# A change to a kernel

A Trainium2 kernel in raw Bass. Each change is traced through the code before it is run; then its result is given, and at the end why.

## The inputs

From the reference program:

~~~python
D_MODEL = 1024
BATCH = 1
SEQ = 512
DEPTH = 1
CTX_LEN = 256
GRID_W = 64
N_MIXERS = 2
EPS = 1e-6
N_MOD = 6
HG_EXPAND = 128
HG_HEADS = D_MODEL // HG_EXPAND
HG_DV = D_MODEL // HG_HEADS
HG_CHUNK = 64
N_HG_PROJ = 5
POOL_WINDOWS = (2, 4, 8, 16)
POOL_GROUPS = len(POOL_WINDOWS)
POOL_GDIM = D_MODEL // POOL_GROUPS
N_EXPERTS = 16
N_EXPERT_GROUPS = 4
EXPERTS_PER_GROUP = N_EXPERTS // N_EXPERT_GROUPS
TOP_K = 2
D_EXPERT = 256
DEPTH_2 = 2
CHUNK = 64
N_CONV_LAYERS = (DEPTH_2 + 1) // 2
N_GDN_LAYERS = DEPTH_2 // 2
CONV_WIDTH = 3
GDN_HEADS = 8
GDN_HEAD_DIM = D_MODEL // GDN_HEADS
GDN_QK_DIM = GDN_HEADS * GDN_HEAD_DIM
GDN_V_DIM = GDN_HEADS * GDN_HEAD_DIM
GDN_CONV_WIDTH = 4
GDN_IN_DIM = 2 * GDN_QK_DIM + 2 * GDN_V_DIM + 2 * GDN_HEADS
N_GROUPS = 8
EXPERTS_PER_GROUP_2 = 8
N_EXPERTS_2 = N_GROUPS * EXPERTS_PER_GROUP_2
D_EXPERT_2 = D_MODEL // 4
D_SHARED = D_MODEL // 2
MOE_BLOCK = 128
NORM_EPS = 1e-6
_drawn_inputs = setup_inputs
def setup_inputs(seed=0):
    out = dict(first_inputs(seed))
    for name, value in second_inputs(seed + 1).items():
        if name != "x":
            out[name + "_2"] = value
    return out
def setup_inputs(seed=0):
    import zlib
    import numpy as np
    out = dict(_drawn_inputs(seed))
    spreads = {}
    factors = {'ctx': 27.267,
     'c_ctx': 6.793,
     'hg_lb_bwd': 2.975,
     'gdn_norm_w_2': 14.11,
     'moe_group_b_2': 5.052,
     'moe_expert_b_2': 5.57,
     'hg_lb_fwd': 4.157}
    for name, (base, spread) in spreads.items():
        noise = np.random.default_rng([zlib.crc32(name.encode()), seed]).standard_normal(out[name].shape)
        drawn = base * np.exp(spread * noise) if base else spread * noise
        out[name] = __import__('jax').numpy.asarray(drawn.astype(out[name].dtype))
    for name, factor in factors.items():
        out[name] = (out[name] * factor).astype(out[name].dtype)
    return out
~~~

## The kernel

This version passes the check below. Parts that the changes do not touch are left out, as marked.

~~~python
F = 1024
NTOK = 512
NCTX = 256
EPS = 1e-6
def program(nc, I, out, dump=None, trace=None):
    import concourse.bass as bass
    from concourse import mybir
    from contextlib import ExitStack
    f32 = mybir.dt.float32
    i32 = mybir.dt.int32
    ACT = mybir.ActivationFunctionType
    ALU = mybir.AluOpType
    AX = mybir.AxisListType.X
    PH = ['start']
    ctx = ExitStack()
    ctx.__enter__()
    def sb(name, shape, dt=f32):
        return ctx.enter_context(nc.sbuf_tensor(name, shape, dt))
    def sem(name):
        return ctx.enter_context(nc.semaphore(name))
    class Queue:
        def __init__(self, name, chained):
            self.sem, self.n, self.ops, self.chained, self.first = sem(name), 0, [], chained, []
            self.outer = []
        def put(self, fn, waits=(), mark=True):
            waits = list(waits) + self.first
            self.first = []
# ... lines 28 to 34 stand in the diff
                self.n += 1
                self.ops[-1][2] = (self.sem, 1)
            return (self.sem, self.n)
        def begin(self):
            self.last()
            self.outer.append((self.ops, self.n))
            self.ops = []
        def end(self, over):
            self.last()
            outer, before = self.outer.pop()
            made = [(self.sem, before, self.n - before)] if self.n > before else []
            def dmas(ops):
# ... lines 47 to 54 stand in the diff
    PEQ, VEQ, ACQ, GPQ = Queue("s_pe", False), Queue("s_ve", True), Queue("s_ac", True), Queue("s_gp", True)
    SPQ = Queue("s_sp", False)
    QS = (SPQ, PEQ, VEQ, GPQ, ACQ)
    class Dma:
        def __init__(self, name, queue, n, once=False):
            self.q, self.sems, self.n, self.once = queue, [sem(f"{name}{i}") for i in range(n)], 0, once
        def put(self, fn, waits=()):
            s = self.sems[self.n % len(self.sems)]
            turn = self.n // len(self.sems)
            self.n += 1
            waits = list(waits) + ([(s, 16 * turn)] if turn else [])
            if self.q.chained and self.q.n:
# ... lines 67 to 73 stand in the diff
            return [(s, 16 * ((self.n - i + k - 1) // k)) for i, s in enumerate(self.sems) if self.n > i]
    RINGN = 8
    RD = Dma("d_ring", SPQ, RINGN)
    LD = Dma("d_ld", SPQ, 12)
    AD = Dma("d_act", ACQ, 8)
    GD = Dma("d_gp", GPQ, 8)
    def V(fn, *w):
        return VEQ.put(fn, w)
    def A(fn, *w):
        return ACQ.put(fn, w)
    def G(fn, *w):
        return GPQ.put(fn, w)
    def mm(o, l, r, st, sp, *w):
        PEQ.put(lambda e: e.matmul(o, l, r, start=st, stop=sp), w, mark=None)
    def tr(o, i, *w):
        PEQ.put(lambda e: e.transpose(o, i, ident[:, :]), w, mark=None)
    def act(o, i, f, *w, **kw):
        return A(lambda e: e.activation(o, i, f, **kw), *w)
    def tables():
        ACQ.put(lambda e: e.preload_act_table_set("natural_log_exp_and_others"), mark=False)
    def tt(Q, o, a, b, op, *w):
        return Q(lambda e: e.tensor_tensor(o, a, b, op), *w)
    def ts(Q, o, a, s1, s2, op0, op1, *w):
        if s2 is None:
            return Q(lambda e: e.tensor_scalar(o, a, s1, None, op0), *w)
        return Q(lambda e: e.tensor_scalar(o, a, s1, s2, op0, op1), *w)
    def stt(o, a, s, b, op0, op1, *w):
        return V(lambda e: e.scalar_tensor_tensor(o, a, s, b, op0, op1), *w)
    def red(o, a, op, *w):
        return V(lambda e: e.tensor_reduce(o, a, AX, op), *w)
    def cp(Q, o, a, *w):
        return Q(lambda e: e.tensor_copy(o, a), *w)
    def barrier():
        marks = [q.last() for q in (PEQ, VEQ, ACQ, GPQ)] + LD.marks() + AD.marks() + GD.marks()
        for q in (PEQ, VEQ, ACQ, GPQ):
            q.first = q.first + [m for m in marks if m[1]]
        return marks
    ring = sb("ring", [128, RINGN * 2048])
    ar = sb("arena", [128, 32256])
    ident, ones, triS, b64 = (sb(n, [128, 128]) for n in ("ident", "ones", "triS", "b64"))
    mf = sb("mf", [128, 128])
    mfi, mbi = sb("mfi", [128, 128], i32), sb("mbi", [128, 128], i32)
    mbc, mbsc, idc = (sb(n, [128, 64]) for n in ("mbc", "mbsc", "idc"))
    levc = [sb(f"lev{n}", [128, 64]) for n in (8, 16, 32, 64)]
    smask = sb("smask", [128, 768])
    iota = sb("iota", [128, 128])
# ... lines 120 to 125 stand in the diff
    mod2 = sb("mod2", [128, 96])
    nrm = sb("nrm", [128, 64])
    small = sb("small", [128, 256])
    lbc = sb("lbc", [128, 80])
    vec = sb("vec", [128, 432])
    PS = ctx.enter_context(nc.psum_tensor("PS", [128, 8, 512], f32))
    def view(off, *shape):
        n = 1
        for s in shape:
            n *= s
        v = ar[:, off:off + n]
        if len(shape) == 1:
            return v
        names = "abcd"[:len(shape)]
        return v.rearrange(f"p ({' '.join(names)}) -> p {' '.join(names)}", **dict(zip(names, shape)))
    def bc(a, *shape):
        return a.to_broadcast([a.shape[0], *shape])
    class Bank:
        def __init__(self, i):
            self.i, self.ap, self.free = i, PS[:, i, :], (VEQ.sem, 0)
# ... lines 146 to 149 left out
        def get(self):
            self.n += 1
            return self.which[(self.n - 1) % len(self.which)]
    allb = Banks(banks)
    EXTRA = {8: 14336, 9: 29768}
    class Unit:
        done = None
    class Ring:
        def __init__(self, slots, held):
            self.slots, self.n, self.held = slots, 0, held
        def load(self, src, k, reg=None):
# ... lines 161 to 166 left out
            waits = [lambda: before.done] if before else []
            dst = u.ap
            u.ready = RD.put(lambda e: e.dma_start(dst, src(e) if callable(src) else src), waits)
            return u
        def cols(self, w, c0):
            return self.load(w[:, c0:c0 + 256].rearrange("(k p) n -> p k n", p=128), 8)
    R = Ring(list(range(RINGN)), {})
    RA = Ring([6, 7], R.held)
    def fill(o, v):
        return G(lambda e: e.memset(o, v))
    def sel(o, i, pattern, base, cm, op=ALU.is_ge, fillv=0.0):
        return G(lambda e: e.affine_select(out=o, in_=i, pattern=pattern, compare_op=op, fill=fillv,
                                           base=base, channel_multiplier=cm))
    fill(ident[:, :], 0.0)
# ... lines 181 to 187 stand in the diff
        sel(v, ones[:, :].rearrange("p (j b) -> p j b", b=b), [[-b, 128 // b], [0, b]], 0, 1)
        return sel(v, v, [[b, 128 // b], [0, b]], b - 1, -1)
    mb, mbs, *lev = (view(256 + 128 * i, 128) for i in range(6))
    blockmask(b64, 64)
    sel(mf[:, :], b64[:, :], [[1, 128]], 0, -1)
    sel(mb[:, :], b64[:, :], [[-1, 128]], 0, 1)
    sel(mbs[:, :], b64[:, :], [[-1, 128]], -1, 1)
    G(lambda e: e.tensor_copy(mfi[:, :], mf[:, :]))
    G(lambda e: e.tensor_copy(mbi[:, :], mb[:, :]))
    for m, b in zip(lev, (8, 16, 32, 64)):
        blockmask(m, b)
    for i in (3, 2, 1):
        tt(G, lev[i][:, :], lev[i][:, :], lev[i - 1][:, :], ALU.subtract)
    for o, m in zip((mbc, mbsc, idc, *levc), (mb, mbs, ident, *lev)):
        for half in (slice(0, 64), slice(64, 128)):
# ... lines 203 to 212 left out
    consts = GPQ.last()
    crep = [view(15104 + 256 * i, 8, 32) for i in range(2)]
    stage = view(16384, 4, 128)
    z0 = V(lambda e: e.memset(stage, 0.0))
    rows = lambda v: v.rearrange("(r p) -> r p", p=128)
    loads = []
    def stage_in(j, r, src):
        loads.append(LD.put(lambda e: e.dma_start(stage[r:r + src.shape[0], j, :], src), [z0]))
    BM, N1, N2, LF, LB, CC = 0, 48, 56, 64, 80, 96
    stage_in(0, BM, rows(I["b_mod"][0]))
    stage_in(0, N1, rows(I["norm1_g"][0]))
    stage_in(0, N2, rows(I["norm2_g"][0]))
    stage_in(0, LF, I["hg_lb_fwd"].rearrange("a (r p) -> (a r) p", p=128))
    stage_in(0, LB, I["hg_lb_bwd"].rearrange("a (r p) -> (a r) p", p=128))
    stage_in(0, CC, rows(I["c"][0]))
    stage_in(0, CC + 8, rows(I["c_ctx"]))
    stage_in(0, CC + 16, rows(I["c_2"][0]))
    stage_in(1, 0, I["ada_b_2"].rearrange("a (r p) -> (a r) p", p=128))
    stage_in(1, 96, I["conv_w_2"][0].rearrange("a (r p) -> (a r) p", p=128))
    stage_in(2, 0, I["gdn_conv_w_2"][0].rearrange("a (r p) -> (a r) p", p=128))
    stage_in(3, 0, I["norm_w_2"].rearrange("a b (r p) -> (a b r) p", p=128))
# ... lines 234 to 240 stand in the diff
    tables()
    zc = [V(lambda e, o=o: e.memset(o, 0.0)) for o in crep][-1]
    cp(V, crep[0][:, :, 0:2], sc[:, 0:16].rearrange("p (v k) -> p k v", k=8), silu_c, zc)
    crep_done = cp(V, crep[1][:, :, 0], sc[:, 16:24])
    ROWV = {}
    at = 0
    vl = []
    for name, src in (("gnorm", I["hg_gnorm"][0]), ("gdn_norm", I["gdn_norm_w_2"][0]), ("rb", I["router_b"]),
                      ("gb0", I["moe_group_b_2"][0]), ("eb0", I["moe_expert_b_2"][0]),
                      ("gb1", I["moe_group_b_2"][1]), ("eb1", I["moe_expert_b_2"][1]),
                      ("alog", I["gdn_a_log_2"][0]), ("dt", I["gdn_dt_bias_2"][0])):
        n = src.shape[0]
        ROWV[name] = vec[:, at:at + n]
        vl.append(LD.put(lambda e, o=ROWV[name], s=src: e.dma_start(o, s.partition_broadcast(128))))
        at += n
    V(lambda e: e.memset(small[:, 128:129], 0.0), *vl, b0.free)
    PH[0] = 'mod1'
# ... lines 258 to 260 left out
    mread = [(PEQ.sem, 0)] * 2
    def mod_unit(w, u, which, nv, bias, dest, turn, ring_):
        un = ring_.cols(w, 256 * u)
        b = turn.get()
        for r_ in range(2):
            for j in range(4):
                mm(b.ap[32 * j:32 * j + 32, 0:256], crep[which][:, 4 * r_ + j, :], un.ap[:, 4 * r_ + j, :],
                   r_ == 0, r_ == 1, un.ready, crep_done, b.free)
        un.done = PEQ.last()
        i = mcount[0] % 2
        mcount[0] += 1
        b.free = j = act(mrows[i], b.ap[:, 0:256], ACT.Copy, un.done, mread[i])
        mod_flush()
        mpend.append(lambda: mod_turn(i, j, u, nv, bias, dest, turn))
    def mod_flush():
        while mpend:
            mlast[0] = mpend.pop()()
        return mlast[0]
    def mod_turn(i, j, u, nv, bias, dest, turn):
        b = turn.get()
        for f in range(2):
            tr(b.ap[:, f * 128:(f + 1) * 128], mrows[i][:, f * 128:(f + 1) * 128], j, b.free)
        mread[i] = pk = PEQ.last()
        t3 = mtmp[:, 0:2 * nv].rearrange("p (f v) -> p f v", v=nv)
        b.free = red(t3, b.ap[:, 0:256].rearrange("p (f j v) -> p f v j", j=4, v=32)[:, :, 0:nv, :], ALU.add, pk)
        return tt(V, dest[:, 2 * u:2 * u + 2, :], t3, bc(bias[:, 2 * u:2 * u + 2].unsqueeze(2), 2, nv), ALU.add)
    m1 = mod1[:, :].rearrange("p (f v) -> p f v", v=2)
    m2 = [mod2[:, 48 * i:48 * i + 48] for i in range(2)]
    PH[0] = 'norm1'
    xl = view(20480, 4, F)
# ... lines 291 to 305 stand in the diff
        return rsqrt(dst[:, 0:len(tiles)], n, ACQ.last())
    def rsqrt(s, n, *w):
        act(s, s, ACT.Ln, *w, scale=1.0 / n, bias=epsc[:, 0:1])
        return act(s, s, ACT.Exp, scale=-0.5)
    rs = small[:, 64:80]
    r = rstd_of(rs, [xc[:, t, :] for t in range(2)] + [xl[:, t, :] for t in range(4)], F, view(19456, F), jc, jl)
# ... lines 312 to 317 stand in the diff
        for t in range(2):
            tr(b.ap[:, t * 128:(t + 1) * 128], xc[:, t, k * 128:(k + 1) * 128], xn_done, b.free)
# ... lines 320 to 327 stand in the diff
    j = VEQ.last()
    act(lt, nd, ACT.Abs, j)
    act(lt, lt, ACT.Exp, scale=-1.0)
    j = act(lt, lt, ACT.Ln, bias=ones[:, 0:1])
    ts(V, la, nd, 0.0, None, ALU.max, None)
    tt(V, la, la, lt, ALU.add, j)
    tt(V, lbm, la, nd, ALU.subtract)
    ts(V, la, la, -1.0, None, ALU.mult, None)
    ts(V, lbm, lbm, -1.0, None, ALU.mult, None)
    barrier()
    PH[0] = 'vg'
    w_in = I["hg_w_in"][0]
    v = view(6144, 6, F)
    sg = view(12288, 4, F)
    og = view(16384, 4, F)
    for u in range(4):
        un = R.cols(w_in, F + 256 * u)
# ... lines 345 to 352 left out
        un.done = pk
# ... lines 354 to 358 left out
        zd.append(GD.put(lambda e, o=o[ne * c_:, :], p=p: e.dma_start(
            o.rearrange("(t p) d -> p t d", p=p), bc(zrow[0:p].unsqueeze(1), o.shape[0] // p, F)), [zr]))
    P0 = 20480
    qt_, kt_, kd, qcz = [], [], [], []
    for o in (P0, 12288):
        qt_.append(view(o, 512))
        kt_.append(view(o + 512, 512))
        kd.append(view(o + 1024, 768))
        qcz.append(view(o + 1792, 8, 128))
    kdz = view(P0 + 2816, 12, 128)
    scT = [view(P0 + 4352, 4, 128), view(P0 + 4864, 4, 128)]
    Sall = view(P0 + 5376, 8, 128)
    Stm = view(P0 + 6400, 2, 128)
    qT = view(P0 + 6656, 512)
    T = [view(P0 + 7168 + 768 * i, 768) for i in range(6)]
    assert P0 + 7168 + 768 * 6 <= 32256
# ... lines 375 to 380 stand in the diff
    def step(g):
        next(g, None)
    def proj(it):
        h, d = it // 2, it % 2
        if it % 4 == 0:
            hgu["q"] = R.cols(w_in, 128 * h)
            hgu[0] = R.cols(w_in, 2 * F + 128 * h)
            hgu[1] = R.cols(w_in, 3 * F + 128 * h)
        off = 128 * (h % 2)
        un = hgu[d]
        for k in range(8):
            mm(banks[1].ap, un.ap[:, k, off:off + 128], hT[:, k, 256:768], k == 0, k == 7, un.ready, banks[1].free)
        yield
        for k in range(8):
            mm(banks[2].ap[:, 0:256], un.ap[:, k, off:off + 128], hT[:, k, 0:256], k == 0, k == 7, banks[2].free)
        un.done = PEQ.last()
# ... lines 397 to 451 left out
    def body(it):
        h, d = it // 2, it % 2
        i = it % 2
        hc = slice(128 * h, 128 * h + 128)
# ... lines 456 to 461 left out
        pk = PEQ.last()
# ... lines 463 to 471 left out
        ba.free = k1 = cp(V, kz[64:128, 0:4, 1, :], a4[64:128])
        act(kz[0:64, 4:6, 0, :], b4[0:64], ACT.Copy, pk)
        bb.free = k2 = act(kz[64:128, 4:6, 1, :], b4[64:128], ACT.Copy)
        m, o, src = (mfi, mbi)[d], scT[d], bs.ap.rearrange("p (t c) -> p t c", c=128)
        bs.free = sco = V(lambda e, o=o, m=m, src=src: e.copy_predicated(o, bc(m[:, :].unsqueeze(1), 4, 128), src), ps_)
# ... lines 477 to 479 left out
        for s0 in (0, 4, 8):
# ... lines 481 to 485 left out
            for x_, n in enumerate(part):
                s_ = s0 + x_
                kv = b.ap[:, x_ * 128:(x_ + 1) * 128]
                if s_ < 3:
                    dst = Stm[:, s_ % 2, :]
                else:
                    dst = Sall[:, s_ - 3 if d == 0 else 10 - s_, :]
                if s_ == 0:
                    st = cp(V, dst, kv, pk, pe)
                else:
                    st = stt(dst, prev, dec[i][:, n:n + 1], kv, ALU.mult, ALU.add, pk, M_["dec", it], pe)
                prev = dst
            b.free = st
        M_["st", it] = st
        yield
        b = pb.get()
        for p in range(4):
            o = b.ap[:, p * 128:(p + 1) * 128]
            mm(o, scT[d][:, p, :], v[:, 2 + p, hc], True, False, sco, b.free)
            for n in (2 * p, 2 * p + 1):
                mm(o, qcz[i][:, n, :], Sall[:, n, :], False, n % 2 == 1, st, *made)
        M_["pe", it] = pk = PEQ.last()
        yield
        b3 = b.ap.rearrange("p (t c) -> p t c", c=128)
# ... lines 510 to 516 stand in the diff
        for _ in range(n):
            i, u = ada.pop(0)
            if i < 0:
                mod_unit(I["w_mod"][0], u, 0, 2, colA[:, BM:BM + 48], m1, pb, RA)
            else:
                mod_unit(I["ada_w_2"][i], u, 1, 1, colB[:, 48 * i:48 * i + 48], m2[i].unsqueeze(2), pb, RA)
    PH[0] = 'hgrn'
    R.slots, R.n = [0, 1, 2, 3, 4, 5], 0
    for it in (0, 1):
        for _ in proj(it):
            pass
        if it == 0:
            for _ in elem(0):
                pass
    for it in range(16):
        B = body(it)
# ... lines 533 to 535 left out
        step(B)
        step(B)
        step(P)
        ada_units(2)
        step(E)
        step(B)
        step(P)
        ada_units(2)
        step(E)
        step(B)
# ... lines 546 to 587 stand in the diff
            b = turn.get()
            for t in range(4):
                tr(b.ap[:, t * 128:(t + 1) * 128], src[:, t, k * 128:(k + 1) * 128], b.free, *w)
            pk = PEQ.last()
            o = dst[:, k, :]
            if ab is None:
                b.free = act(o, b.ap, ACT.Copy, pk) if k % 2 else cp(V, o, b.ap, pk)
            elif k % 2:
                b.free = act(o, b.ap, ACT.Identity, pk, jab, scale=ab[:, k:k + 1], bias=ab[:, 8 + k:9 + k])
            else:
                b.free = ts(V, o, b.ap, ab[:, k:k + 1], ab[:, 8 + k:9 + k], ALU.mult, ALU.add, pk)
            last.append(b.free)
            if then and k:
                then(k - 1, last[-2])
        if then:
            then(7, last[-1])
        return last[-2:]
    def row_of(col, dst, diag, *w):
        d3 = diag.rearrange("p (k j) -> p k j", j=128)
        j = tt(G, d3, bc(ident[:, :].unsqueeze(1), 8, 128), bc(col.unsqueeze(2), 8, 128), ALU.mult, ACQ.last(), VEQ.last(), *w)
        for n in range(2):
            b = allb.get()
            mm(b.ap, ones[:, :], diag[:, n * 512:(n + 1) * 512], True, True, j, b.free)
            pk = PEQ.last()
            b.free = act(dst[:, n * 512:(n + 1) * 512], b.ap, ACT.Copy, pk)
        return b.free
    def out_proj(aT, w, kt, evac, *waits):
        for u in range(4):
            un = R.cols(w, 256 * u) if kt == 8 else None
            for p in range(2):
                b = allb.get()
                for t in (2 * p, 2 * p + 1):
                    for k in range(8):
                        mm(b.ap[:, (t % 2) * 256:(t % 2) * 256 + 256], aT[:, k, t * 128:(t + 1) * 128], un.ap[:, k, :],
                           k == 0, k == 7, un.ready, b.free, *waits)
# ... lines 623 to 631 stand in the diff
        o = tmpo[:, cnt[0] % 2]
        cnt[0] += 1
        fr = tt(V, o, b, bc(grow[:, 256 * u:256 * u + 256].unsqueeze(1), 2, 256), ALU.mult, pk, gr)
# ... lines 635 to 641 stand in the diff
    xn_d = nc.dram_tensor("xn_d", (NTOK, F), f32, kind="Internal").ap()
    XN, H2T = view(4096, 4, F), view(8192, 8, 512)
    RT0 = 12288
    XG = [view(16384 + 1024 * i, F) for i in range(3)]
    XGT = [view(19456 + 1024 * i, 8, 128) for i in range(2)]
    SG = [view(21504 + 256 * i, 256) for i in range(2)]
    AA = [view(22016 + 256 * i, 256) for i in range(2)]
    AT = [view(22528 + 256 * i, 2, 128) for i in range(2)]
    YB = [view(23040 + 1024 * i, F) for i in range(2)]
    GROW, DIAG = view(25088, F), view(26112, F)
    SHA = view(27136, 4, 512)
# ... lines 653 to 659 stand in the diff
        NB, y_d = NS + NV, y_ds[NE]
        NY = (NE + NOV) * C
        th = thr[:, 16:16 + NTH] if G_ == 1 else thr[:, 0:NTH]
        PH[0] = f'moe{layer}r'
        NR = 16 if layer < 0 else 73
        rt = [RT0]
        def tmp(*shape, dt=None):
            n = 1
            for s in shape:
                n *= s
            o = view(rt[0], *shape)
# ... lines 671 to 684 stand in the diff
        def logits(k, j):
# ... lines 686 to 692 stand in the diff
            PEQ.put(lambda e, o=o, i_=i_: e.transpose(o, i_, ident[0:NR, 0:NR]), [b.free, j], mark=None)
        pk = PEQ.last()
        gr = row_of(gate_col, GROW, RTX[:, 0:1024], pk)
        if layer < 0:
            gr = row_of(colD[:, 64:72], view(27136, F), RTX[:, 1024:2048])
        L = tmp(4, NR)
        b3 = b.ap[:, 0:4 * NR].rearrange("p (t n) -> p t n", n=NR)
        BIG = 1024.0
        def first_max(a, n, g, oh, mx, cand, mn=None):
            red(mx, a, ALU.max)
            tt(V, cand, a, bc(mx.unsqueeze(2), g, n), ALU.is_ge)
            stt(cand, cand, -BIG, bc(iota[:, 0:n].unsqueeze(1), g, n), ALU.mult, ALU.add)
            mn = RTY[:, 0:g] if mn is None else mn
            red(mn, cand, ALU.min)
# ... lines 707 to 770 left out
        pk = PEQ.last()
# ... lines 772 to 786 left out
        b.free = VEQ.last()
# ... lines 788 to 817 left out
        pk = PEQ.last()
# ... lines 819 to 821 left out
        b.free = VEQ.last()
# ... lines 823 to 862 left out
        PH[0] = f'moe{layer}b'
        free = dict(xg=[zx] * 3, xgt=[zx] * 2, at=[zx] * 2, yb=[None] * 2, sg=[zx] * 2, aa=[zx] * 2)
# ... lines 865 to 872 left out
        def turn(n):
# ... lines 874 to 883 left out
            for k in range(4, 8):
                bb.free = act(XGT[i][:, k, :], bb.ap[:, (k - 4) * 128:(k - 3) * 128], ACT.Identity, pk, free["xgt"][i],
                              scale=ab[:, k:k + 1], bias=ab[:, 8 + k:9 + k])
# ... lines 887 to 905 left out
        def loads(n, ws):
# ... lines 907 to 965 left out
        S = shared_steps() if shared is not None else iter(())
        next(S, None)
        for n in range(NS):
# ... lines 969 to 973 left out
            if n + 1 < NS:
                turn(n + 1)
            if n:
                loads(n - 1, (2,))
                down(n - 1)
# ... lines 979 to 984 stand in the diff
        loads(NS - 1, (2,))
        down(NS - 1)
        PH[0] = f'moe{layer}o'
        barrier()
        def fetch(e):
            count[e] = e.value_load(nvi[0:1, 0:1], min_val=0, max_val=NOV)
        for q in QS:
            q.put(fetch, [ei_done], mark=False)
# ... lines 993 to 1008 left out
        done = barrier()
        PH[0] = f'moe{layer}c'
# ... lines 1011 to 1014 left out
        def mix(t):
# ... lines 1016 to 1020 left out
            if layer < 0:
                tt(V, XN[:, t, :], XN[:, t, :], GROW, ALU.mult, gr)
                j = tt(V, x[:, t, :], x[:, t, :], XN[:, t, :], ALU.add)
                return square(t, x[:, t, :], 0, j)
            return square(t, XN[:, t, :], 0, j)
        def final(t, r):
            return stt(x[:, t, :], x[:, t, :], rs[:, t:t + 1], view(27136, F), ALU.mult, ALU.mult, r, gr)
        return tiles(mix, final if layer < 0 else post(GROW, gr), after)
    def square(t, src, c, *w):
        ss = rs[:, c + t:c + t + 1]
        act(DIAG, src, ACT.Square, *w, accum_out=ss)
        return rsqrt(ss, F)
    def post(grow, gr, *w):
        def f(t, r):
            stt(XN[:, t, :], XN[:, t, :], rs[:, t:t + 1], grow, ALU.mult, ALU.mult, r, gr)
# ... lines 1036 to 1042 stand in the diff
            if i < 4:
                m[i] = first(i)
            if 0 <= i - 1 < 4:
                j = second(i - 1, m[i - 1])
                if after:
                    m[i - 1] = after(i - 1, j)
            if after and 0 <= i - 2 < 4:
                j = norm_x(i - 2, m[i - 2])
        return j
    def again(t, j):
        return square(t, x[:, t, :], 4, j)
    def x_tile(t):
# ... lines 1055 to 1061 stand in the diff
    abn = [[nrm[:, 32 * i + 16 * s:32 * i + 16 * s + 16] for s in range(2)] for i in range(2)]
    gts = [[small[:, 192 + 16 * i + 8 * s:200 + 16 * i + 8 * s] for s in range(2)] for i in range(2)]
    for i in range(2):
        for s in range(2):
            ab(abn[i][s], colD[:, 32 * i + 16 * s:32 * i + 16 * s + 8], m2[i], 3 * s)
            tt(V, gts[i][s], m2[i][:, 24 * s + 16:24 * s + 24], colD[:, 32 * i + 16 * s + 8:32 * i + 16 * s + 16], ALU.mult)
    PH[0] = 'conv'
    h0 = transposed(XN, H2T, xn, ab=abn[0][0])
# ... lines 1070 to 1072 left out
    wc = I["conv_in_w_2"][0]
    cw = lambda i, f: colB[:, 96 + 8 * i + f:97 + 8 * i + f]
    for p in range(4):
        us = [R.cols(wc, F * s + 256 * p) for s in (1, 2, 0)]
        for f in range(2):
# ... lines 1078 to 1086 left out
            bs[0].free = j = act(cg, bs[0].ap, ACT.Copy, ms[0], VEQ.last())
            bs[1].free = tt(V, u, cg, bs[1].ap, ALU.mult, ms[1], j)
            ts(V, y, u, cw(2, ft), None, ALU.mult, None)
            stt(y[:, 1:512], u[:, 0:511], cw(1, ft), y[:, 1:512], ALU.mult, ALU.add)
            stt(y[:, 2:512], u[:, 0:510], cw(0, ft), y[:, 2:512], ALU.mult, ALU.add)
            bs[2].free = tt(V, y, y, bs[2].ap, ALU.mult, ms[2])
    gr = row_of(gts[0][0], GROW, DIAG)
    def keep_rows(u, p, b, pk):
        o = XN[:, 2 * p:2 * p + 2, 256 * u:256 * u + 256]
        return act(o, b, ACT.Copy, pk) if p else cp(V, o, b, pk)
    out_proj(YT, I["conv_out_w_2"][0], 8, keep_rows, VEQ.last())
    xn = tiles(lambda t: square(t, XN[:, t, :], 0, VEQ.last()), post(GROW, gr), again)
    if dump:
# ... lines 1100 to 1106 stand in the diff
    PH[0] = 'gdn0'
    x_d = nc.dram_tensor("x_d", (NTOK, F), f32, kind="Internal").ap()
    xs = AD.put(lambda e: e.dma_start(x_d.rearrange("(t p) d -> p t d", p=128), x), [VEQ.last()])
    hG = H2T
    hg_done = transposed(XN, hG, xn, ab=abn[1][0])
    barrier()
    wi = I["gdn_in_w_2"][0]
    z = view(0, 4, F)
    WBA = view(28672, 8, 16)
    jb = LD.put(lambda e: e.dma_start(WBA, wi[:, 4096:4112].rearrange("(k p) n -> p k n", p=128)), barrier())
    Uu = view(4096, 4, F)
    nwT = view(12288, 8, 512)
    qdT = view(16384, 8, 512)
    kde = view(20480, 4, F)
    atT = view(24576, 8, 256)
# ... lines 1122 to 1131 left out
        un = R.cols(wi, 3 * F + 256 * u)
# ... lines 1133 to 1140 left out
        un.done = pk
# ... lines 1142 to 1149 left out
    pk = PEQ.last()
    ba = tl(4, 16)
    b.free = cp(V, ba, b.ap[:, 0:64].rearrange("p (t n) -> p t n", n=16), pk)
# ... lines 1153 to 1158 left out
    act(g1, g1, ACT.Exp, scale=-1.0)
# ... lines 1160 to 1170 left out
    pk = PEQ.last()
    cp(V, gc.rearrange("p t h -> p (t h)"), b.ap[:, 0:32], pk)
    b.free = j = tt(V, gk.rearrange("p t h -> p (t h)"), b.ap[:, 32:64], gc.rearrange("p t h -> p (t h)"), ALU.subtract)
# ... lines 1174 to 1176 left out
    decs = tl(8, 8)
    bar = barrier()
    R.slots, R.n = [0, 1, 2, 3], 0
# ... lines 1180 to 1204 left out
    b3 = lambda b: b.ap.rearrange("p (t c) -> p t c", c=128)
# ... lines 1206 to 1209 left out
    PH[0] = 'head'
    def pre(h):
# ... lines 1212 to 1226 left out
        for s, dst in enumerate(Ts[h % 2]):
# ... lines 1228 to 1238 left out
        for _ in range(4):
# ... lines 1240 to 1243 left out
    def norm(h):
# ... lines 1245 to 1255 left out
        b.free = act(qdT[:, h, :], b.ap, ACT.Exp, j)
# ... lines 1257 to 1259 left out
        for n, (sc_, eb) in enumerate(((128.0, 1), (1.0, 0))):
            dst = Ts[h % 2][n]
# ... lines 1262 to 1283 left out
        pk = PEQ.last()
        b.free = cp(V, dst, c3(b), pk)
        return b.free
    def sol(h):
        hc = slice(128 * h, 128 * h + 128)
# ... lines 1289 to 1306 left out
        bk2.free = jn = tt(V, NN, c3(bk2), DS, ALU.mult, ps_)
        bq.free = j = tt(V, XQ, c3(bq), DX, ALU.mult)
# ... lines 1309 to 1313 left out
        pk = PEQ.last()
# ... lines 1315 to 1318 left out
        b, b2 = sbk.get(), sbk.get()
        p1 = quads(b, PT, DC, jd, jdt)
        b.free = j2 = cp(V, P2, c3(b), p1)
        p2 = quads(b2, DC, PT)
        yield
        b2.free = j2t = cp(V, NT, c3(b2), p2)
# ... lines 1325 to 1329 left out
        bvr.free = tt(V, bv, b3(bvr), bc(beta[:, :, h:h + 1], 4, 128), ALU.mult, pk, end)
        yield
        j4 = cp(V, P4, c3(bP4), j4)
        bP4.free = tt(V, XX, XX, P4, ALU.add)
# ... lines 1334 to 1337 left out
        b.free = jx = tt(V, XX, XX, c3(b), ALU.add, p1)
        bkr.free = rv = tt(V, kde[:, :, hc], b3(bkr), bc(gk[:, :, h:h + 1], 4, 128), ALU.mult)
# ... lines 1340 to 1342 left out
        b.free = jm = tt(V, XX, XX, c3(b), ALU.subtract, p1)
# ... lines 1344 to 1356 left out
        b, b0, b1 = (sbk.get() for _ in range(3))
# ... lines 1358 to 1360 left out
        pk = PEQ.last()
        b.free = act(Uu[:, :, hc], b3(b), ACT.Copy, pk)
# ... lines 1363 to 1369 left out
        yield
    for g in (pre(0), norm(0), pre(1)):
        for _ in g:
            pass
    for h in range(8):
        N = norm(h + 1) if h < 7 else iter(())
        P = pre(h + 2) if h < 6 else iter(())
        for _ in sol(h):
            next(N, None)
            next(P, None)
        for g in (N, P):
            for _ in g:
                pass
# ... lines 1383 to 1418 stand in the diff
    if dump:
# ... lines 1420 to 1434 stand in the diff
    for s in (4, 5, 6, 7):
# ... lines 1436 to 1442 stand in the diff
    xn = tiles(lambda t: square(t, XN[:, t, :], 0, VEQ.last()), post(GROW, gr, x2), again)
    if dump:
        dump("x5", x)
    moe2(1, xn, None)
    fin = AD.put(lambda e: e.dma_start(out[0].rearrange("(t p) d -> p t d", p=128), x), [VEQ.last()])
    block = ctx.enter_context(nc.Block())
    ends = AD.marks()
    def emit(q, tailw=()):
        def waits_of(eng, waits, seen):
            need = {}
            for w in waits:
# ... lines 1454 to 1460 left out
        def run(eng, ops, seen):
            for op in ops:
                if op[0] is None:
                    _, over, inner, made = op
                    if not inner:
                        continue
                    with eng.If(over(eng)):
                        run(eng, inner, dict(seen))
                    with eng.Else():
                        for s, before, n in made:
                            if before:
# ... lines 1472 to 1478 stand in the diff
                    trace(i, ph)
                if inc:
                    i.then_inc(*inc)
        def go(eng):
            run(eng, q.ops, {})
# ... lines 1484 to 1488 left out
    block.vector(emit(VEQ))
    block.gpsimd(emit(GPQ))
    block.scalar(emit(ACQ, ends))
# ... lines 1492 to 1513 left out
~~~

## The check

Each version is built for the chip and then run in the instruction-level simulator with its race detector on. The run must end, and the outputs must be finite and agree with the reference within bounds. A version can fail by a data race, a semaphore race, a deadlock, NaN or inf, wrong values, a read of memory that it has not written, or a refusal by the build. The simulator fills memory that was never written with NaN and refuses most reads of bytes that still belong to an earlier tile.

## Change 1, to the kernel above

~~~diff
--- before.py
+++ after.py
@@ -28,7 +28,7 @@
             if self.chained and self.n:
                 waits.append((self.sem, self.n))
             self.n += bool(mark)
-            self.ops.append([fn, waits, (self.sem, 1) if mark else mark, PH[0]])
+            self.ops.append([fn, waits, (self.sem, 1) if mark else mark, None, PH[0]])
             return (self.sem, self.n)
         def last(self):
             if self.ops and self.ops[-1][0] is not None and self.ops[-1][2] is None:
@@ -47,8 +47,8 @@
                 for i in ops:
                     if i[0] is None:
                         yield from dmas(i[2])
-                    elif i[2] and i[2][1] == 16 and i[4] is not None:
-                        yield (i[2][0], i[4], 16)
+                    elif i[2] and i[3] is not None:
+                        yield (i[2][0], i[3], 16)
             made += dmas(self.ops)
             outer.append([None, over, self.ops, made])
             self.ops = outer
@@ -67,7 +67,7 @@
                 waits.append((self.q.sem, self.q.n))
             waits += self.q.first
             self.q.first = []
-            self.q.ops.append([fn, waits, (s, 16), PH[0], None if self.once else 16 * turn])
+            self.q.ops.append([fn, waits, (s, 16), None if self.once else 16 * turn, PH[0]])
             return (s, 16 * (turn + 1))
         def marks(self):
             k = len(self.sems)
@@ -120,6 +120,7 @@
     thr = sb("thr", [128, 24])
     epsc = sb("epsc", [128, 2])
     tok1 = sb("tok1", [128, 4])
+    wrt = sb("wrt", [128, 584])
     cols = sb("cols", [128, 512])
     sc = sb("sc", [128, 24])
     mod1 = sb("mod1", [128, 96])
@@ -181,7 +182,7 @@
     fill(ones[:, :], 1.0)
     fill(epsc[:, 0:1], EPS)
     fill(epsc[:, 1:2], 128 * EPS)
-    sel(ident[:, :], ident[:, :], [[-1, 128]], 0, 1, ALU.not_equal, 1.0)
+    jid = sel(ident[:, :], ident[:, :], [[-1, 128]], 0, 1, ALU.not_equal, 1.0)
     sel(triS[:, :], ones[:, :], [[1, 128]], -1, -1)
     def blockmask(o, b):
         v = o[:, :].rearrange("p (j b) -> p j b", b=b)
@@ -234,7 +235,7 @@
     stage_in(3, 64, rows(I["final_g"]))
     b0 = allb.get()
     for j in range(4):
-        tr(b0.ap[:, j * 128:(j + 1) * 128], stage[:, j, :], consts, *loads)
+        tr(b0.ap[:, j * 128:(j + 1) * 128], stage[:, j, :], jid, *loads)
     b0.free = act(cols[:, :], b0.ap, ACT.Copy, PEQ.last())
     colA, colB, colC, colD = (cols[:, j * 128:(j + 1) * 128] for j in range(4))
     silu_c = act(sc[:, :], colA[:, CC:CC + 24], ACT.Silu)
@@ -291,15 +292,6 @@
     xc = view(24576, 2, F)
     jc = LD.put(lambda e: e.dma_start(xc, I["ctx"][0].rearrange("(t p) d -> p t d", p=128)))
     jl = LD.put(lambda e: e.dma_start(xl, I["x"][0].rearrange("(t p) d -> p t d", p=128)))
-    for u in range(8):
-        mod_unit(I["w_mod"][0], u, 0, 2, colA[:, BM:BM + 48], m1, allb, R)
-    mod_flush()
-    ABS1 = small[:, 0:48]
-    def ab(dst, g, mod, ch):
-        stt(dst[:, 0:8], mod[:, 8 * ch + 8:8 * ch + 16], 1.0, g, ALU.add, ALU.mult)
-        return cp(V, dst[:, 8:16], mod[:, 8 * ch:8 * ch + 8])
-    ab(ABS1[:, 0:16], colA[:, N1:N1 + 8], m1[:, :, 1], 0)
-    ab1 = ab(ABS1[:, 16:32], colA[:, N1:N1 + 8], m1[:, :, 0], 0)
     def rstd_of(dst, tiles, n, scratch, *w):
         for i, t in enumerate(tiles):
             act(scratch, t, ACT.Square, *w, accum_out=dst[:, i:i + 1])
@@ -312,6 +304,15 @@
     for t in range(6):
         xt = xc[:, t, :] if t < 2 else xl[:, t - 2, :]
         xn_done = ts(V, xt, xt, rs[:, t:t + 1], None, ALU.mult, None, r)
+    for u in range(8):
+        mod_unit(I["w_mod"][0], u, 0, 2, colA[:, BM:BM + 48], m1, allb, R)
+    mod_flush()
+    ABS1 = small[:, 0:48]
+    def ab(dst, g, mod, ch):
+        stt(dst[:, 0:8], mod[:, 8 * ch + 8:8 * ch + 16], 1.0, g, ALU.add, ALU.mult)
+        return cp(V, dst[:, 8:16], mod[:, 8 * ch:8 * ch + 8])
+    ab(ABS1[:, 0:16], colA[:, N1:N1 + 8], m1[:, :, 1], 0)
+    ab1 = ab(ABS1[:, 16:32], colA[:, N1:N1 + 8], m1[:, :, 0], 0)
     hT = view(0, 8, 768)
     for k in range(8):
         b, b2 = allb.get(), allb.get()
@@ -320,8 +321,8 @@
         for t in range(4):
             tr(b2.ap[:, t * 128:(t + 1) * 128], xl[:, t, k * 128:(k + 1) * 128], b2.free)
         pk = PEQ.last()
-        b.free = ts(V, hT[:, k, 0:256], b.ap[:, 0:256], ABS1[:, k:k + 1], ABS1[:, 8 + k:9 + k], ALU.mult, ALU.add, pk)
-        b2.free = act(hT[:, k, 256:768], b2.ap, ACT.Identity, pk, ab1, scale=ABS1[:, 16 + k:17 + k], bias=ABS1[:, 24 + k:25 + k])
+        b.free = ts(V, hT[:, k, 0:256], b.ap[:, 0:256], ABS1[:, k:k + 1], ABS1[:, 8 + k:9 + k], ALU.mult, ALU.add, pk, consts)
+        b2.free = act(hT[:, k, 256:768], b2.ap, ACT.Identity, pk, ab1, consts, scale=ABS1[:, 16 + k:17 + k], bias=ABS1[:, 24 + k:25 + k])
     nd, la, lbm, lt = (lbc[:, 16 * i:16 * i + 16] for i in range(4))
     for d, c0 in enumerate((LF, LB)):
         tt(V, nd[:, 8 * d:8 * d + 8], colA[:, c0 + 8:c0 + 16], colA[:, c0:c0 + 8], ALU.subtract)
@@ -375,6 +376,7 @@
     zz = [G(lambda e, o=o: e.memset(o, 0.0)) for o in (qcz[0], qcz[1], kdz, scT[0], scT[1])][-1]
     dec = [small[:, 80:92], small[:, 160:172]]
     ch = lambda a: a.rearrange("p (n c) -> p n c", c=64)
+    hs = small[:, 96:128].rearrange("p (t h) -> p t h", h=8)
     pb = Banks(banks[3:8])
     hgu = {}
     M_ = {}
@@ -510,7 +512,9 @@
         if d == 0:
             M_["o"] = b.free = act(og[:, :, hc], b3, ACT.Copy, pk, *zd)
         else:
-            M_["o"] = b.free = tt(V, og[:, :, hc], og[:, :, hc], b3, ALU.add, pk, M_["o"])
+            j = tt(V, og[:, :, hc], og[:, :, hc], b3, ALU.add, pk, M_["o"])
+            for t in range(4):
+                M_["o"] = b.free = act(b3[:, t, :], og[:, t, hc], ACT.Square, j, accum_out=hs[:, t, h:h + 1])
         yield
     ada = [(-1, u) for u in range(8, 24)] + [(i, u) for i in range(2) for u in range(24)]
     def ada_units(n):
@@ -546,42 +550,13 @@
         step(P)
         step(E)
         step(B)
-    mods = mod_flush()
-    for u in range(4):
-        un = R.cols(w_in, 4 * F + 256 * u)
-        for p in range(2):
-            b = allb.get()
-            for t in (2 * p, 2 * p + 1):
-                for k in range(8):
-                    mm(b.ap[:, (t % 2) * 256:(t % 2) * 256 + 256], hT[:, k, 256 + t * 128:256 + (t + 1) * 128],
-                       un.ap[:, k, :], k == 0, k == 7, un.ready, b.free)
-            pk = PEQ.last()
-            o = sg[:, 2 * p:2 * p + 2, 256 * u:256 * u + 256]
-            b.free = act(o, b.ap.rearrange("p (t n) -> p t n", t=2), ACT.Silu, pk, M_["pe", 15], mods)
-        un.done = pk
-    for t in range(4):
-        o = sg[:, t, :].rearrange("p (h d) -> p h d", d=128)
-        tt(G, o, o, bc(ROWV["gnorm"].unsqueeze(1), 8, 128), ALU.mult, ACQ.last())
-    tables()
+    mod_flush()
     ab(ABS1[:, 32:48], colA[:, N2:N2 + 8], m1[:, :, 0], 3)
     barrier()
     if dump:
         dump("o", og)
     R.slots, R.n = list(range(RINGN)), 0
     PH[0] = 'hgout'
-    hs = small[:, 96:128].rearrange("p (t h) -> p t h", h=8)
-    oT = view(6144, 8, 512)
-    x = view(0, 4, F)
-    jx = LD.put(lambda e: e.dma_start(x, I["x"][0].rearrange("(t p) d -> p t d", p=128)), barrier())
-    for t in range(4):
-        sq = view(20480 + 1024 * t, F)
-        j = act(sq, og[:, t, :], ACT.Square)
-        red(hs[:, t, :], sq.rearrange("p (h d) -> p h d", d=128), ALU.add, j)
-    j = rsqrt(small[:, 96:128], 128, VEQ.last())
-    for t in range(4):
-        o3 = og[:, t, :].rearrange("p (h d) -> p h d", d=128)
-        tt(V, o3, o3, bc(hs[:, t, :].unsqueeze(2), 8, 128), ALU.mult, j)
-        tt(V, og[:, t, :], og[:, t, :], sg[:, t, :], ALU.mult)
     def transposed(src, dst, *w, ab=None, turn=allb, then=None):
         last, jab = [], VEQ.last()
         for k in range(8):
@@ -623,9 +598,44 @@
                 pk = PEQ.last()
                 b.free = evac(u, p, b.ap.rearrange("p (t n) -> p t n", t=2), pk)
             un.done = pk
-    mo = transposed(og, oT, VEQ.last())
+    oT = view(6144, 8, 512)
+    x = view(0, 4, F)
     grow = view(25600, F)
     gr = row_of(m1[:, 16:24, 0], grow, view(26624, F))
+    j = rsqrt(small[:, 96:128], 128)
+    for t in range(4):
+        o3 = og[:, t, :].rearrange("p (h d) -> p h d", d=128)
+        tt(V, o3, o3, bc(hs[:, t, :].unsqueeze(2), 8, 128), ALU.mult, j)
+        tt(V, o3, o3, bc(ROWV["gnorm"].unsqueeze(1), 8, 128), ALU.mult)
+    mo, jg = [], []
+    def turn_gated(u):
+        for k in (2 * u, 2 * u + 1):
+            b = allb.get()
+            for t in range(4):
+                tr(b.ap[:, t * 128:(t + 1) * 128], og[:, t, k * 128:(k + 1) * 128], b.free, *jg[u])
+            pk = PEQ.last()
+            b.free = act(oT[:, k, :], b.ap, ACT.Copy, pk) if k % 2 else cp(V, oT[:, k, :], b.ap, pk)
+            mo.append(b.free)
+    for u in range(4):
+        un = R.cols(w_in, 4 * F + 256 * u)
+        js = []
+        for p in range(2):
+            b = allb.get()
+            for t in (2 * p, 2 * p + 1):
+                for k in range(8):
+                    mm(b.ap[:, (t % 2) * 256:(t % 2) * 256 + 256], hT[:, k, 256 + t * 128:256 + (t + 1) * 128],
+                       un.ap[:, k, :], k == 0, k == 7, un.ready, b.free)
+            pk = PEQ.last()
+            c = slice(256 * u, 256 * u + 256)
+            b.free = act(sg[:, 2 * p:2 * p + 2, c], b.ap.rearrange("p (t n) -> p t n", t=2), ACT.Silu, pk)
+            js.append(tt(V, og[:, 2 * p:2 * p + 2, c], og[:, 2 * p:2 * p + 2, c], sg[:, 2 * p:2 * p + 2, c], ALU.mult, b.free))
+        jg.append(js)
+        un.done = pk
+        if u:
+            turn_gated(u - 1)
+    jx = LD.put(lambda e: e.dma_start(x, I["x"][0].rearrange("(t p) d -> p t d", p=128)), [PEQ.last()])
+    turn_gated(3)
+    tables()
     tmpo = view(27648, 2, 2, 256)
     cnt = [0]
     def add_gated(u, p, b, pk):
@@ -635,7 +645,7 @@
         xs = x[:, 2 * p:2 * p + 2, 256 * u:256 * u + 256]
         tt(V, xs, xs, o, ALU.add, jx)
         return fr
-    out_proj(oT, I["hg_w_out"][0], 8, add_gated, *mo)
+    out_proj(oT, I["hg_w_out"][0], 8, add_gated, *mo[-2:])
     barrier()
     if dump:
         dump("x1", x)
@@ -653,7 +663,17 @@
     WR = view(29184, 8, 73)
     RTX = view(29768, 2048)
     RTY = view(31816, 64)
-    def moe(layer, NE, ab, wg, wu, wd, shared, gate_col, xn, after):
+    def router_weights(layer, *w):
+        NR = 16 if layer < 0 else 73
+        o = wrt[:, 0:8 * NR].rearrange("p (k n) -> p k n", n=NR)
+        if layer < 0:
+            parts = ((o, I["router_w"]),)
+        else:
+            parts = ((o[:, :, 0:8], I["moe_group_w_2"][layer]), (o[:, :, 8:72], I["moe_expert_w_2"][layer]),
+                     (o[:, :, 72:73], I["shared_gate_w_2"][layer]))
+        return o, [LD.put(lambda e, o=o, s=s: e.dma_start(o, s.rearrange("(k p) n -> p k n", p=128),
+                                                          allow_slow_non_contiguous=True), w) for o, s in parts]
+    def moe(layer, NE, ab, wg, wu, wd, shared, gate_col, xn, after, router):
         G_ = 1 if layer < 0 else 2
         W, C, NTH, NOV = ((128, 128, 3, 7), (64, 40, 12, 26))[G_ - 1]
         NS, NV = NE // G_, NOV // G_
@@ -671,14 +691,8 @@
             rt[0] += n
             assert rt[0] <= 14336
             return o if dt is None else o.bitcast(dt)
-        wr = view(29184, 8 * NR).rearrange("p (k n) -> p k n", n=NR)
-        pre = barrier()
-        if layer < 0:
-            jw = [LD.put(lambda e: e.dma_start(wr, I["router_w"].rearrange("(k p) n -> p k n", p=128)), pre)]
-        else:
-            jw = [LD.put(lambda e, o=o, s=s: e.dma_start(o, s.rearrange("(k p) n -> p k n", p=128), allow_slow_non_contiguous=True), pre)
-                  for o, s in ((wr[:, :, 0:8], I["moe_group_w_2"][layer]), (wr[:, :, 8:72], I["moe_expert_w_2"][layer]),
-                               (wr[:, :, 72:73], I["shared_gate_w_2"][layer]))]
+        wr, jw = router
+        barrier()
         zx = [G(lambda e, o=o: e.memset(o, 0.0)) for o in XG][-1]
         xd = AD.put(lambda e: e.dma_start(xn_d.rearrange("(t p) d -> p t d", p=128), XN), [xn])
         bL = banks[7]
@@ -686,7 +700,8 @@
             mm(bL.ap[0:NR, :], wr[:, k, :], H2T[:, k, :], k == 0, k == 7, bL.free, j, *jw)
         transposed(XN, H2T, xn, ab=ab, turn=Banks(banks[0:6]), then=logits)
         LT = DIAG[0:NR, 0:512]
-        bL.free = j = act(LT, bL.ap[0:NR, :], ACT.Copy, PEQ.last())
+        pk_router = PEQ.last()
+        bL.free = j = act(LT, bL.ap[0:NR, :], ACT.Copy, pk_router)
         b = banks[6]
         for t in range(4):
             o, i_ = b.ap[:, t * NR:(t + 1) * NR], LT[:, t * 128:(t + 1) * 128]
@@ -979,6 +994,8 @@
             if 0 < n < NS - 1:
                 loads(n + 1, (0, 1))
             next(S, None)
+            if n == 4 and layer < 1:
+                ahead.append(router_weights(layer + 1, pk_router))
         hidden(NS - 1)
         for _ in S:
             pass
@@ -1036,7 +1053,7 @@
             return tt(V, x[:, t, :], x[:, t, :], XN[:, t, :], ALU.add, *w)
         return f
     def norm_x(t, r):
-        return ts(V, XN[:, t, :], x[:, t, :], rs[:, 4 + t:5 + t], None, ALU.mult, None, r)
+        return act(XN[:, t, :], x[:, t, :], ACT.Copy, r, scale=rs[:, 4 + t:5 + t])
     def tiles(first, second, after):
         m, j = {}, None
         for i in range(4 + 2):
@@ -1055,7 +1072,8 @@
         return square(t, x[:, t, :], 4, VEQ.last())
     for t in range(4):
         xn = norm_x(t, x_tile(t))
-    xn = moe(-1, 16, ABS1[:, 32:48], I["moe_w_gate"][0], I["moe_w_up"][0], I["moe_w_down"][0], None, m1[:, 40:48, 0], xn, again)
+    ahead = [router_weights(-1)]
+    xn = moe(-1, 16, ABS1[:, 32:48], I["moe_w_gate"][0], I["moe_w_up"][0], I["moe_w_down"][0], None, m1[:, 40:48, 0], xn, again, ahead[-1])
     if dump:
         dump("x2", x)
     PH[0] = 'b2'
@@ -1100,7 +1118,7 @@
         dump("x3", x)
     def moe2(i, xn, after):
         return moe(i, 64, abn[i][1], I["moe_w_gate_2"][i], I["moe_w_up_2"][i], I["moe_w_down_2"][i],
-            (I["shared_w_gate_2"][i], I["shared_w_up_2"][i], I["shared_w_down_2"][i]), gts[i][1], xn, after)
+            (I["shared_w_gate_2"][i], I["shared_w_up_2"][i], I["shared_w_down_2"][i]), gts[i][1], xn, after, ahead[-1])
     xn = moe2(0, xn, again)
     if dump:
         dump("x4", x)
@@ -1383,36 +1401,55 @@
     barrier()
     PH[0] = 'rec'
     oR = view(8192, 4, F)
-    S_, Sd, vn = (ring[:, 8192 + 1024 * i:9216 + 1024 * i] for i in range(3))
+    Sp = [ring[:, 8192 + 1024 * i:9216 + 1024 * i] for i in range(2)]
+    Sd, vn, sq = (ring[:, 10240 + 1024 * i:11264 + 1024 * i] for i in range(3))
     s3 = lambda a: a.rearrange("p (h d) -> p h d", d=128)
-    fill(S_, 0.0)
-    jv = fill(vn, 0.0)
-    js = jv
-    two = [PS[:, 2 * i:2 * i + 2, :].rearrange("p a n -> p (a n)") for i in range(4)]
-    fr = [[] for _ in range(4)]
+    js = [fill(Sp[0], 0.0)] * 2
+    hh_ = [slice(0, 512), slice(512, 1024)]
+    hd = lambda h: slice(128 * h, 128 * h + 128)
+    fr = {}
+    po = {}
+    jz = None
+    def read_out(p, Q, Q2):
+        j = act(sq, oR[:, p, :], ACT.Square, VEQ.last())
+        red(hs[:, p, :], s3(sq), ALU.add, j)
+        j = rsqrt(hs[:, p, :], 128, VEQ.last())
+        tt(Q, s3(oR[:, p, :]), s3(oR[:, p, :]), bc(hs[:, p, :].unsqueeze(2), 8, 128), ALU.mult, j)
+        return tt(Q2, oR[:, p, :], oR[:, p, :], z[:, p, :], ALU.mult)
     for n in range(8):
         p, off = n // 2, 64 * (n % 2)
         half = slice(off, off + 64)
         cs = slice(64 * n, 64 * n + 64)
-        A_, B_, C_ = (0, 2, 1) if n % 2 == 0 else (3, 2, 1)
-        hs_ = [slice(128 * h, 128 * h + 128) for h in range(8)]
-        for h in range(8):
-            mm(two[A_][half, hs_[h]], nwT[:, h, cs], S_[:, hs_[h]], True, True, js, jv, *fr[A_])
-        pk = PEQ.last()
-        jsd = tt(G, s3(Sd), s3(S_), bc(decs[:, :, n:n + 1], 8, 128), ALU.mult, js)
-        jn = tt(V, vn[half, :], two[A_][half, :], Uu[half, p, :], ALU.add, pk)
-        fr[A_] = [jn]
-        for h in range(8):
-            mm(two[B_][:, hs_[h]], kde[half, p, hs_[h]], vn[half, hs_[h]], True, True, jn, *fr[B_])
-        pkv = PEQ.last()
-        for h in range(8):
-            mm(two[C_][half, hs_[h]], qdT[:, h, cs], S_[:, hs_[h]], True, False, *fr[C_])
-            mm(two[C_][half, hs_[h]], atT[half, h, p * 64:(p + 1) * 64], vn[half, hs_[h]], False, True)
-        po = PEQ.last()
-        fr[C_] = [act(oR[half, p, :], two[C_][half, :], ACT.Copy, po)]
-        js = tt(V, S_, Sd, two[B_], ALU.add, pkv, po, jsd)
-        fr[B_] = [js]
-        jv = po
+        Sn, Sx = Sp[n % 2], Sp[(n + 1) % 2]
+        A_ = [PS[:, (0, 6)[n % 2] + f, :] for f in range(2)]
+        B_ = [PS[:, 4 + f, :] for f in range(2)]
+        C_ = [PS[:, 2 + f, :] for f in range(2)]
+        pa, jn, pb_ = [0, 0], [0, 0], [0, 0]
+        loc = lambda h: slice(128 * (h % 4), 128 * (h % 4) + 128)
+        for f in range(2):
+            for h in range(4 * f, 4 * f + 4):
+                mm(A_[f][half, loc(h)], nwT[:, h, cs], Sn[:, hd(h)], True, True, js[f], *fr.get(("A", n % 2, f), []))
+            pa[f] = PEQ.last()
+        jsd = [tt(G, s3(Sd[:, hh_[f]]), s3(Sn[:, hh_[f]]), bc(decs[:, 4 * f:4 * f + 4, n:n + 1], 4, 128), ALU.mult, js[f])
+               for f in range(2)]
+        for f in range(2):
+            jn[f] = tt(V, vn[half, hh_[f]], A_[f][half, :], Uu[half, p, hh_[f]], ALU.add, pa[f], *po.get((n - 2, f), []))
+            fr["A", n % 2, f] = [jn[f]]
+            for h in range(4 * f, 4 * f + 4):
+                mm(B_[f][:, loc(h)], kde[half, p, hd(h)], vn[half, hd(h)], True, True, jn[f], *fr.get(("B", f), []))
+            pb_[f] = PEQ.last()
+        for f in range(2):
+            js[f] = tt(V, Sx[:, hh_[f]], Sd[:, hh_[f]], B_[f], ALU.add, pb_[f], jsd[f], *po.get((n - 1, f), []))
+            fr["B", f] = [js[f]]
+            for h in range(4 * f, 4 * f + 4):
+                mm(C_[f][half, loc(h)], qdT[:, h, cs], Sn[:, hd(h)], True, False, *fr.get(("C", f), []))
+                mm(C_[f][half, loc(h)], atT[half, h, p * 64:(p + 1) * 64], vn[half, hd(h)], False, True)
+            k_ = PEQ.last()
+            po[n, f] = [k_]
+            fr["C", f] = [act(oR[half, p, hh_[f]], C_[f][half, :], ACT.Copy, k_)]
+        if n % 2 and n < 7:
+            jz = read_out(p, G, G)
+    jz2 = read_out(3, V, V)
     for b in banks:
         b.free = VEQ.last()
     barrier()
@@ -1420,15 +1457,6 @@
         dump("og", oR)
     PH[0] = 'gdnout'
     OT = view(12288, 8, 512)
-    for t in range(4):
-        sq = view(20480 + 1024 * t, F)
-        j = act(sq, oR[:, t, :], ACT.Square)
-        red(hs[:, t, :], sq.rearrange("p (h d) -> p h d", d=128), ALU.add, j)
-    j = rsqrt(small[:, 96:128], 128, VEQ.last())
-    for t in range(4):
-        o3 = oR[:, t, :].rearrange("p (h d) -> p h d", d=128)
-        tt(V, o3, o3, bc(hs[:, t, :].unsqueeze(2), 8, 128), ALU.mult, j)
-        jz = tt(V, oR[:, t, :], oR[:, t, :], z[:, t, :], ALU.mult)
     end = barrier()
     x2 = LD.put(lambda e: e.dma_start(x, x_d.rearrange("(t p) d -> p t d", p=128)), end)
     R.slots, R.n = [4, 5, 6, 7, 0, 1, 2, 3], 0
@@ -1436,7 +1464,7 @@
         u = Unit()
         u.done = end
         R.held[s] = u
-    mo = transposed(oR, OT, jz)
+    mo = transposed(oR, OT, jz, jz2)
     j = barrier()
     gr = row_of(gts[1][0], GROW, DIAG)
     out_proj(OT, I["gdn_out_w_2"][0], 8, keep_rows, *mo)
@@ -1472,7 +1500,7 @@
                                 eng.wait_ge(s, before)
                             eng.sem_inc(s, n)
                     continue
-                fn, waits, inc, ph = op[:4]
+                fn, waits, inc, _, ph = op
                 waits_of(eng, waits, seen)
                 i = fn(eng)
                 if trace and i is not None:
~~~

### Trace

1. Hunks in order.
 - `Queue.put`, `dmas`, `Dma.put`, `run`: op records become five fields, with the DMA's earlier count at index 3 and the phase at 4.
 - `wrt`: new [128,584] SBUF tensor.
 - `jid`: the `stage` transposes wait on it instead of `consts`; `consts` moves to the `hT` writes.
 - The first eight `mod_unit` calls and `ab` move behind the x normalisation.
 - `hs` = small[96:128] moves up; `body` with d=1 adds four Square ops into PSUM `b3` with accumulators in `hs`.
 - Gate projection moves behind the barrier, with `turn_gated`; the x load moves behind it.
 - Router weights go to `wrt` and are loaded one layer ahead.
 - `norm_x` moves to ScalarE.
 - `rec`: two state buffers, half-width chains, `read_out` inside the loop.

2. Op records. `put` writes `[fn, waits, inc, None, PH[0]]`, and `Dma.put` writes `[fn, waits, (s, 16), None if self.once else 16 * turn, PH[0]]`. `last` still edits index 2. `dmas` reads `i[3]`: a compute op has None and is skipped; a first-turn DMA has 0, which `is not None`, so it is yielded. The conditional record has four fields, but both readers test `[0] is None` before unpacking. `fn, waits, inc, _, ph = op` matches five. Closed.

3. Space for `wrt`, in bytes per partition. Ring 65536 and arena 129024 give 194560. The 128-wide tensors ident, ones, triS, b64, mf, mfi, mbi, iota give 4096; mbc, mbsc, idc 768; levc 1024; smask 3072: 203520. Then thr 96, epsc 8, tok1 16, cols 2048, sc 96, mod1 384, mod2 384, nrm 256, small 1024, lbc 320, vec 1728: 209880. Adding 2336 gives 212216. The Trainium skill's SBUF page gives about 208 KiB usable. That leaves about 600 bytes, enough for rounding the two tiny tensors up. No other `sb(` is printed. It fits, narrowly.

4. Constants. GpSimd's queue is chained, so `jid` implies the fills of `ident`, `ones` and both `epsc` columns, all issued before it. The transposes need only `ident`; ScalarE's Ln takes `epsc` after an act that waited on those transposes. Which constant work may still run? `mb, mbs, *lev` live in arena 256..1024, inside `hT` (0..6144). The first `hT` write on VectorE and on ScalarE each carry `consts`. Printed writers before that use 15104 up (crep), 16384 (stage), 19456 (scratch), 20480 and 24576, which do not meet 256..1024. Some scratch in the constant block is left out. `copy_predicated` masks are read only past a barrier that includes GPQ.

5. Moved normalisation. `xn_done` waits `r`, the last ScalarE op, itself behind Squares that waited `jc, jl`. Each `mod_unit` reads `crep` behind `crep_done` and writes `m1`. `ab1` is still made before its use in `hT`, and VectorE's own use of ABS1 is chained. Closed.

6. Squares in `body`. `j = tt(V, og..., b3, ...)` reads PSUM and writes og; `act(b3[:, t, :], og[:, t, hc], ACT.Square, j, accum_out=hs[:, t, h:h + 1])` waits on it, so ScalarE takes the bank after VectorE has finished. fp32 into PSUM is legal for ScalarE by the Trainium skill's PSUM page. `b.free` becomes the fourth act, so TensorE's next start there waits. For h=0 the accumulators are columns 96, 104, 112, 120; for h=7, 103 to 127; none repeats, and `dec` (80:92, 160:172) does not meet them. `M_["o"]` for the next head is rewritten at d=0 first.

7. Gate. Does `sg` (12288..16384) overwrite crep at 15104 or the second `qt_` set? The barrier precedes it now, covering PE and ScalarE. `oT` (6144..10240) lies on `v`, also behind that barrier. `x` (0..4096) lies on `hT`: its load waits `[PEQ.last()]`, taken after u=3's matmuls and `turn_gated(2)`, so every `hT` read is done. The wait cannot hang, since the gate weights were put on SPQ before it.

8. Gate values. `og` is scaled by `hs` and gnorm on chained VectorE, then multiplied by `sg` with wait `b.free`, the Silu. `turn_gated(0)` runs in u=1 with `jg[0]`, both halves' products; columns k=0,1 are 0..255, exactly u=0. u=3's follow the loop. `mo[-2:]` is k=6 on VectorE and k=7 on ScalarE, each chained, so all eight writes are covered. `tables()` follows the last Silu.

9. Router weights. Layer -1 loads 128 columns with no earlier user. Layer 0 is put at n=4 (NS=16) with `pk_router`, marked after the logits matmuls that read `wr`; layer 1 likewise from layer 0 (NS=32). The 73-wide pieces are 0:8, 8:72, 72:73, and 8*73=584. `ahead[-1]` at the calls is -1, 0 and 1 in turn. Logits wait `*jw`. The same-semaphore order of LD is kept by `(s, 16 * turn)`. Whether an unprinted line still used the old `pre` is left out.

10. `norm_x` on ScalarE. `r` is the ScalarE rsqrt, behind a square that waited VectorE's last write of x; VectorE's XN reads precede that write. Readers get `xn`: the transposes and the `xn_d` DMA. A [128,1] scale is an operand ACTIVATE takes; the skill does not say that Copy refuses it, though it says Copy has special operand handling. A slight build doubt remains, since the printed Copy calls carry no scale.

11. `rec`, n=0: state Sp[0], next Sp[1]; A banks 0,1, B 4,5, C 2,3. PE issues A0, A1, B0, B1, C0, C1. A waits `js[f]`, the fill. B waits `jn[f]`, written into partitions 0..63 of vn, the only ones it reads, so the dropped vn fill is not needed. `js` writes Sp[1] while C reads Sp[0]: disjoint.

12. n=1: A uses 6,7. `js[f]` writes Sp[0], last read by C at n=0: `po[0, f]`. GpSimd's n=0 read of Sp[0] was waited through `jsd` by VectorE's previous `js`. Sd is rewritten by GpSimd only after `js[f]`, its reader. n=2: vn[0:64] waits `po[0, f]`, and banks 0,1 wait `jn` of n=0. n=7 writes Sp[0] behind `po[6, f]`. Each C head is start then accumulate at once, so a neighbour's bit clear loses no open sum.

13. `read_out` at n=1: Square follows the four ScalarE copies of oR (n=0,1 give partitions 0..127). `sq` is reused behind `VEQ.last()`, after the earlier reduction. GpSimd's products wait the rsqrt and touch SBUF only. No cycle: GpSimd waits ScalarE, which waits VectorE ops already issued. `sq` ends at ring column 13312, in slot 6, later held until `end`. Whether other live data sat at 11264..13312 depends on left-out lines. Transposes wait `jz, jz2` behind a barrier.

14. No fault follows from the printed lines. The riskiest new access is the double-buffered state write into `Sx`, closed by `*po.get((n - 1, f), [])` with the chained `jsd` wait. Residual risk is the margin of about 600 bytes, Copy with a pointer scale, and unprinted scratch. The forecast is a pass.

Verdict before the run: it passes the check (chance of passing: 82 in 100).

### Result

The version passed the check.

## Why change 1 passed

A near version failed with a data race:

~~~text
RaceCondition: Single-core race (core 0)
WRITE(arena) without proper synchronization with prior op READ(arena) which is Pool instruction #47, but this WRITE is only synchronized with Pool instructions through #10.
Prior Instruction I-22584 :  PL TensorCopy wait:S[s_gp]>=41 out=[dt.float32@iota_set:[[128, 128], [1, 128]]] in=[dt.int32@arena_set:[[32256, 128], [1, 128]]]  update:S[s_gp]++1
[cut]
~~~

From that version to this one:

~~~diff
--- before.py
+++ after.py
@@ -322,6 +322,6 @@
             tr(b2.ap[:, t * 128:(t + 1) * 128], xl[:, t, k * 128:(k + 1) * 128], b2.free)
         pk = PEQ.last()
-        b.free = ts(V, hT[:, k, 0:256], b.ap[:, 0:256], ABS1[:, k:k + 1], ABS1[:, 8 + k:9 + k], ALU.mult, ALU.add, pk)
-        b2.free = act(hT[:, k, 256:768], b2.ap, ACT.Identity, pk, ab1, scale=ABS1[:, 16 + k:17 + k], bias=ABS1[:, 24 + k:25 + k])
+        b.free = ts(V, hT[:, k, 0:256], b.ap[:, 0:256], ABS1[:, k:k + 1], ABS1[:, 8 + k:9 + k], ALU.mult, ALU.add, pk, consts)
+        b2.free = act(hT[:, k, 256:768], b2.ap, ACT.Identity, pk, ab1, consts, scale=ABS1[:, 16 + k:17 + k], bias=ABS1[:, 24 + k:25 + k])
     nd, la, lbm, lt = (lbc[:, 16 * i:16 * i + 16] for i in range(4))
     for d, c0 in enumerate((LF, LB)):
~~~

The easiest place to break is the early start. Of the constant block, the `stage` transposes now wait only on `jid`, while `consts = GPQ.last()` covers the whole constant block, part of which works in the arena: `mb, mbs, *lev = (view(256 + 128 * i, 128) for i in range(6))`. Later `hT = view(0, 8, 768)` overwrites that space. The new `consts` waits on the two kinds of `hT` write order VectorE and ScalarE behind the whole constant block on Pool.

The near version lacked only those two waits. Its message names Pool instruction #47, a TensorCopy from int32 arena data into `iota`, and an arena write synchronized only through #10. Pool is a chained queue: the TensorCopy waits `s_gp>=41`, so it is likely mark 42, five below its number. By the same offset #10 is mark 5, and `jid` is the fifth printed Pool put. The writer is cut from the message, and the copy's source lines are left out; the write is one of the `hT` writes, since the two versions differ only in the `consts` waits there and the race is gone; which engine made it is not shown.

The deciding rule comes from the message: a write by one engine needs a wait that reaches another engine's earlier read of the same bytes. The Trainium skill agrees that engines run in parallel and order only through semaphores. The earlier kernel had `consts` on the `stage` transposes.

On a chip. No chip run of this version is shown, and a pass in the simulator leaves that open.

The trace in hindsight. Step 4 decided it: it asked which constant work may still run, placed the masks in arena 256..1024 inside `hT`, and closed it with the `consts` waits on both engines. The read in the near message is another one, of int32 scratch feeding `iota`; the step only noted that some scratch was left out, and the same waits cover it. Step 14 ranked the state write into `Sx` as riskiest, while the near run broke at step 4's place.

The space sum recounts to 212216 bytes, about 600 under the usable 212,800 or so. The pass settles, for build and simulator, that space, Copy with a pointer scale, and the left-out users of ring columns 11264..13312. Steps 4, 9 and 13 leaned on left-out lines.

To carry over. When an early wait is narrowed from a whole setup block to one of its instructions, look for scratch that the rest of the block still reads, and check that the first later write over that memory, on each engine that makes one, waits for the whole block.
